# A change to a kernel

A Trainium2 kernel in Tile for eight cores. Each change is traced through the code before it is run; then its result is given, and at the end why.

## The inputs

From the reference program:

~~~python
D_MODEL = 1024
BATCH = 1
SEQ = 512
DEPTH = 2
GRID_W = 64
CTX_LEN = 256
N_MIXERS = 4
NORM_EPS = 1e-6
ROPE_THETA = 10000.0
HEAD_DIM = 64
BLOCK = 128
NEG_INF = -1e30
DIFF_HEADS = D_MODEL // (2 * HEAD_DIM)
DIFF_V_DIM = 2 * HEAD_DIM
DIFF_QK_WIDTH = 2 * DIFF_HEADS * HEAD_DIM
DIFF_V_WIDTH = DIFF_HEADS * DIFF_V_DIM
SHORT_CONV_W = 3
WIN_Q_HEADS = D_MODEL // HEAD_DIM
WIN_KV_HEADS = 4
WIN_GROUP = WIN_Q_HEADS // WIN_KV_HEADS
WINDOW = 128
SPAN = BLOCK + 2 * WINDOW
CONF_CONV_W = 31
D_FF = -(-(8 * D_MODEL) // (3 * 256)) * 256
kernel_name = "hybrid_interleaved_diffusion_block"
_drawn_inputs = setup_float32
def setup_float32(seed: int = 0) -> dict:
    key = jax.random.key(0)
    keys = iter(jax.random.split(key, 48))
    def nrm(shape, std):
        return jax.random.normal(next(keys), shape, jnp.float32) * std
    def gain(shape):
        return 1.0 + nrm(shape, 0.05)
    d = D_MODEL
    n_a, n_b, n_c, n_d = (_n_layers_of(k) for k in range(N_MIXERS))
    return {
        "x": nrm((BATCH, SEQ, d), 1.0),
        "c": nrm((BATCH, d), 1.0),
        "ctx": nrm((BATCH, CTX_LEN, d), 1.0),
        "c_ctx": nrm((d,), 1.0),
        "ada_w": nrm((DEPTH, d, 6 * d), 0.5 * d ** -0.5),
        "ada_b": nrm((DEPTH, 6 * d), 0.02),
        "norm1": gain((DEPTH, d)),
        "norm2": gain((DEPTH, d)),
        "ffn_w_gate_up": nrm((DEPTH, d, 2 * D_FF), d ** -0.5),
        "ffn_w_down": nrm((DEPTH, D_FF, d), D_FF ** -0.5),
        "diff_w_qkv": nrm((n_a, d, 2 * DIFF_QK_WIDTH + DIFF_V_WIDTH), d ** -0.5),
        "diff_w_o": nrm((n_a, DIFF_V_WIDTH, d), DIFF_V_WIDTH ** -0.5),
        "diff_q_norm": gain((n_a, HEAD_DIM)),
        "diff_k_norm": gain((n_a, HEAD_DIM)),
        "diff_lam_q1": nrm((n_a, HEAD_DIM), 0.1),
        "diff_lam_k1": nrm((n_a, HEAD_DIM), 0.1),
        "diff_lam_q2": nrm((n_a, HEAD_DIM), 0.1),
        "diff_lam_k2": nrm((n_a, HEAD_DIM), 0.1),
        "diff_subln": gain((n_a, DIFF_V_DIM)),
        "sc_w_in": nrm((n_b, d, 3 * d), d ** -0.5),
        "sc_conv_w": nrm((n_b, SHORT_CONV_W, d), SHORT_CONV_W ** -0.5),
        "sc_w_out": nrm((n_b, d, d), d ** -0.5),
        "win_w_qkv": nrm((n_c, d, (WIN_Q_HEADS + 2 * WIN_KV_HEADS) * HEAD_DIM), d ** -0.5),
        "win_w_o": nrm((n_c, d, d), d ** -0.5),
        "win_q_norm": gain((n_c, HEAD_DIM)),
        "win_k_norm": gain((n_c, HEAD_DIM)),
        "win_sink": nrm((n_c, WIN_Q_HEADS), 0.5),
        "cf_w_pw1": nrm((n_d, d, 2 * d), d ** -0.5),
        "cf_b_pw1": nrm((n_d, 2 * d), 0.01),
        "cf_dw_w": nrm((n_d, CONF_CONV_W, d), CONF_CONV_W ** -0.5),
        "cf_dw_b": nrm((n_d, d), 0.01),
        "cf_ln_g": gain((n_d, d)),
        "cf_ln_b": nrm((n_d, d), 0.01),
        "cf_w_pw2": nrm((n_d, d, d), d ** -0.5),
        "cf_b_pw2": nrm((n_d, d), 0.01),
    }
def setup_float32(seed=0):
    import zlib
    import numpy as np
    out = dict(_drawn_inputs(seed))
    spreads = {}
    factors = {'diff_q_norm': 8.0,
     'diff_k_norm': 8.0,
     'diff_lam_q1': 200.0,
     'diff_lam_k1': 3.383,
     'diff_lam_q2': 3.51,
     'diff_subln': 4.124,
     'norm2': 3.703}
    for name, (base, spread) in spreads.items():
        noise = np.random.default_rng([zlib.crc32(name.encode()), seed]).standard_normal(out[name].shape)
        drawn = base * np.exp(spread * noise) if base else spread * noise
        out[name] = jnp.asarray(drawn.astype(out[name].dtype))
    for name, factor in factors.items():
        out[name] = (out[name] * factor).astype(out[name].dtype)
    return out
def setup_inputs():
    return {k: jnp.asarray(v).astype(jnp.bfloat16) for k, v in setup_float32(0).items()}
~~~

## The kernel

This version passes the check below.

~~~python
from contextlib import ExitStack
import math
import numpy as np
import ml_dtypes
import concourse.bass as bass
from concourse import mybir
BF = mybir.dt.bfloat16
F32 = mybir.dt.float32
HF = mybir.dt.float16
ACT = mybir.ActivationFunctionType
ALU = mybir.AluOpType
AX = mybir.AxisListType
ENG = mybir.EngineType
NOSYNC = mybir.DependencyInfo(mybir.DependencyClass.NoSync, mybir.DependencyReason.DATA)
SYNC = mybir.DependencyInfo(mybir.DependencyClass.Sync, mybir.DependencyReason.DATA)
P = 128
NC = 8
GROUPS = [list(range(NC))]
EPS = 1e-6
LAM_INIT = 0.2
TAB_LE = "natural_log_exp_and_others"
TAB_SILU = "silu_and_others"
def input_shard_spec():
    return {"ffn_w_down": (None, ("core_a", "core_b", "hbm"), None)}
def _const_tables():
    m = np.zeros((P, 4, P), np.float32)
    m[:, 0] = np.eye(P)
    for i in range(P):
        if ((i % 64) // 16) % 2 == 0:
            m[i + 16, 1, i] = -1.0
        else:
            m[i - 16, 1, i] = 1.0
    m[:64, 2, :64] = 1.0
    m[64:, 2, 64:] = 1.0
    m[:, 3] = 1.0
    inv = 10000.0 ** (-np.arange(16, dtype=np.float64) / 16)
    ang = np.zeros((P, 64))
    for p in range(P):
        ang[p] = np.arange(64) * inv[p % 16]
    cs = np.stack([np.cos(ang), np.sin(ang)], axis=1).astype(np.float32)
    return m.astype(ml_dtypes.bfloat16), cs
def kernel(tc, ins, outs):
    with tc.manual_schedule(engines={ENG.PE, ENG.Activation, ENG.DVE}):
        _body(tc, ins, outs)
def _body(tc, ins, outs):
    nc = tc.nc
    out = outs[0]
    cm_np, ct_np = _const_tables()
    cm_d = nc.inline_tensor(cm_np, name="constmats")
    ct_d = nc.inline_tensor(ct_np, name="ropetab")
    es = ExitStack()
    sb = es.enter_context(tc.sbuf_pool(name="sb", bufs=1))
    pgs_ = [tc.psum_pool(name="pg", bufs=2)]
    pg = pgs_[0].__enter__()
    sp_cm = tc.sbuf_pool(name="sp", bufs=1)
    pools = [sp_cm.__enter__()]
    def T(shape, dt, name):
        return pools[0].tile(shape, dt, name=name, tag=name)
    def K(shape, dt, name):
        return sb.tile(shape, dt, name=name)
    def after(inst, prev, kind=NOSYNC):
        tc.add_manual_dep(inst.ins, prev.ins.name, kind, reason="order")
    gates = {}
    def gate(name, inst):
        for l in gates.get(name, ()):
            after(l, inst, SYNC)
    queue = []
    def ld(dst, src, win=None, lim=3):
        l = nc.sync.dma_start(out=dst, in_=src)
        if queue:
            after(l, queue[-1])
        if len(queue) >= lim:
            after(l, queue[-lim], SYNC)
        queue.append(l)
        if win:
            gates.setdefault(win, []).append(l)
        return l
    def kp(src):
        return src.rearrange("(k p) c -> p k c", p=P)
    xa = T([P, 6, 1024], BF, "xa")
    own = T([96, 1024], BF, "own")
    cm = K([P, 4, P], BF, "cm")
    ada0 = T([P, 8, 256], BF, "ada0")
    cr = T([16, P], BF, "cr")
    va = T([112, P], BF, "va")
    vb = T([21, P], BF, "vb")
    ct = T([P, 2, 64], F32, "ct")
    wqkv = T([P, 8, 384], BF, "wqkv")
    W = ins["diff_w_qkv"][0]
    xsrc = ins["x"][0].rearrange("(a p) c -> p a c", p=P)
    csrc = ins["ctx"][0].rearrange("(a p) c -> p a c", p=P)
    nc.sync.dma_start(out=cm[:], in_=cm_d[:])
    pid = nc.sync.partition_id()
    nc.scalar.dma_start(out=cr[0:8], in_=ins["c"][0].rearrange("(k p) -> k p", p=P))
    nc.scalar.dma_start(out=cr[8:16], in_=ins["c_ctx"][:].rearrange("(k p) -> k p", p=P))
    nc.scalar.dma_start(out=xa[:, 0:1, :], in_=xsrc[:, 0:1, :])
    nc.scalar.preload_act_table_set(TAB_LE)
    nc.scalar.dma_start(out=xa[:, 1:2, :], in_=xsrc[:, 1:2, :])
    nc.scalar.dma_start(out=ct[:], in_=ct_d[:])
    ld(own[0:64], ins["x"][0, bass.ds(pid * 64, 64), :], lim=99)
    ld(own[64:96], ins["ctx"][0, bass.ds(pid * 32, 32), :], lim=99)
    ld(ada0[:], kp(ins["ada_w"][0][:, bass.ds(pid * 256, 256)]), lim=99)
    nc.gpsimd.dma_start(out=va[0:16], in_=ins["norm1"].rearrange("l (k p) -> (l k) p", p=P))
    nc.gpsimd.dma_start(out=va[16:112], in_=ins["ada_b"].rearrange("l (k p) -> (l k) p", p=P))
    nc.gpsimd.dma_start(out=vb[0:16], in_=ins["norm2"].rearrange("l (k p) -> (l k) p", p=P))
    nc.gpsimd.dma_start(out=vb[16:17], in_=ins["diff_subln"][:])
    nc.gpsimd.dma_start(out=vb[17:18].rearrange("o (a c) -> o a c", a=2), in_=ins["diff_q_norm"][0:1, :].unsqueeze(1).broadcast_to([1, 2, 64]))
    nc.gpsimd.dma_start(out=vb[18:19].rearrange("o (a c) -> o a c", a=2), in_=ins["diff_k_norm"][0:1, :].unsqueeze(1).broadcast_to([1, 2, 64]))
    for j, n in enumerate(("diff_lam_q1", "diff_lam_q2", "diff_lam_k1", "diff_lam_k2")):
        nc.gpsimd.dma_start(out=vb[19 + j // 2:20 + j // 2, 64 * (j % 2):64 * (j % 2) + 64], in_=ins[n][0:1, :])
    for i in (2, 3):
        ld(xa[:, i:i + 1, :], xsrc[:, i:i + 1, :], lim=99)
    for i in range(2):
        ld(xa[:, 4 + i:5 + i, :], csrc[:, i:i + 1, :])
    def qk_cols(j):
        for m in range(2):
            c0 = (1 - j) * 128 + 64 * m
            ld(wqkv[:, :, c0:c0 + 64], kp(W[:, bass.ds(pid * 64 + (j * 1024 + m * 512), 64)]), lim=4)
    qk_cols(1)
    qk_cols(0)
    ld(wqkv[:, :, 256:384], kp(W[:, bass.ds(pid * 128 + 2048, 128)]), lim=4)
    vc = T([3, P], BF, "vc")
    ld(vc[:], ins["sc_conv_w"][0][:, bass.ds(pid * P, P)])
    ada1a = T([P, 8, 512], BF, "ada1a")
    for h in range(4):
        ld(ada1a[:, 2 * h:2 * h + 2, :], kp(ins["ada_w"][0][256 * h:256 * h + 256, bass.ds(pid * 512 + 2048, 512)]))
    wo = K([P, 8, 1024], BF, "wo")
    for h in range(8):
        ld(wo[:, h:h + 1, :], kp(ins["diff_w_o"][0][h * P:(h + 1) * P, :]))
    wgu, wd = [], []
    def load_gu(l, win=None):
        g = wgu[l]
        for j in range(4):
            for q in range(2):
                ld(g[:, 2 * j:2 * j + 2, q * 352:(q + 1) * 352],
                   kp(ins["ffn_w_gate_up"][l][256 * j:256 * j + 256, bass.ds(pid * 352 + q * 2816, 352)]), win)
    def load_d(l, win=None):
        for j in range(3):
            w = 96 if j == 2 else 128
            ld(wd[l][0:w, j, :], ins["ffn_w_down"][l][j * P:j * P + w, :], win)
    for l in range(2):
        wgu.append(K([P, 8, 704], BF, f"wgu{l}"))
        wd.append(K([P, 3, 1024], BF, f"wd{l}"))
    load_gu(0)
    ada1b = K([P, 8, 768], BF, "ada1b")
    for h in range(4):
        ld(ada1b[:, 2 * h:2 * h + 2, :], kp(ins["ada_w"][1][256 * h:256 * h + 256, bass.ds(pid * 768, 768)]))
    load_d(0)
    win = K([P, 8, 384], BF, "win")
    for q in range(2):
        for j in range(3):
            ld(win[:, 4 * q:4 * q + 4, j * 128:(j + 1) * 128], kp(ins["sc_w_in"][0][512 * q:512 * q + 512, bass.ds(pid * 128 + j * 1024, 128)]),
               "A" if (q, j) in ((1, 1), (1, 2)) else None)
    wout = K([P, 8, 1024], BF, "wout")
    for h in range(8):
        ld(wout[:, h:h + 1, :], kp(ins["sc_w_out"][0][h * P:(h + 1) * P, :]), "A")
    load_gu(1, "A")
    load_d(1, "B")
    ident, perm, bones, ones = (cm[:, j, :] for j in range(4))
    epst = K([P, 2], F32, "epst")
    nc.vector.memset(epst[:, 0:1], EPS)
    nc.vector.memset(epst[:, 1:2], -math.log(8.0))
    zz = K([P, 512], BF, "zz")
    nc.vector.memset(zz[:], 0.0)
    wp = [None]
    def warm(n, w=512, pw=None):
        if pw is None:
            pw = wp[0].tile([P, 512], F32, name="pw", tag="bk")
        for _ in range(n):
            nc.tensor.matmul(pw[:, 0:w], lhsT=zz[:, 0:P], rhs=zz[:, 0:w], start=True, stop=True)
    def gather(dst, src, pat="R p f -> S p R f"):
        with tc.collective(replica_groups=GROUPS, shared_outs=[dst], sems=1) as cc:
            (s,) = cc.sems
            inc = cc.remote_dma_broadcast_einops(dst, src, remote_sem=s, repeat=pat)
            cc.wait_inc(s, inc, acquire=[dst])
            return cc.last_trigger
    with tc.psum_pool(name="pa", bufs=4) as pa:
        wp[0] = pa
        def bank(name, dt=F32, shape=None, pool=None):
            return (pool or pa).tile(shape or [P, 512], dt, name=name, tag="bk")
        warm(3)
        cs = T([P, 2, 8, 64], F32, "cs")
        exps = []
        for p0 in (0, 32, 64, 96):
            sl = slice(p0, p0 + 32)
            if p0 % 64 == 0:
                src = ct[sl, :, 0:8].unsqueeze(3).broadcast_to([32, 2, 8, 64])
            else:
                src = ct[sl].unsqueeze(2).broadcast_to([32, 2, 8, 64])
            exps.append((cs[sl], src))
        cos, sin = (cs[:, j].rearrange("p r c -> p (r c)") for j in range(2))
        xT = T([P, 8, 512], BF, "xT")
        xcT = T([P, 8, 256], HF, "xcT")
        mA_s = T([P, 4], F32, "mA_s")
        rw_s = T([3, 96], HF, "rw_s")
        rwg = T([3, 8, 96], HF, "rwg")
        mA = T([P, 8, 4], F32, "mA")
        ew = T([3, P], BF, "ew")
        sel = T([3, 1], BF, "sel")
        e2 = T([96, 3], HF, "e2")
        br = [T([3, P], HF, f"br{j}") for j in range(3)]
        nc.vector.memset(ew[:], 64.0 * EPS)
        nc.vector.memset(ew[0:2], 0.0)
        nc.vector.memset(sel[:], 0.0)
        nc.vector.memset(sel[0:2], 1.0)
        nc.vector.memset(e2[:], 0.0)
        for t in br:
            nc.vector.memset(t[:], 0.0)
        pvc = bank("pvc", BF, [P, 1024])
        nc.tensor.transpose(pvc[:, 0:16], cr[:], ident[0:16, 0:16])
        e16 = T([P, 16], F32, "e16")
        nc.scalar.activation(e16[:], pvc[:, 0:16], ACT.Exp, scale=-1.0)
        nc.vector.tensor_scalar(out=e16[:], in0=e16[:], scalar1=1.0, scalar2=None, op0=ALU.add)
        nc.vector.reciprocal(e16[:], e16[:])
        cT = T([P, 2, 8], HF, "cT")
        nc.vector.tensor_tensor(out=cT[:].rearrange("p a k -> p (a k)"), in0=pvc[:, 0:16], in1=e16[:], op=ALU.mult)
        def flip(i, eng):
            px = bank("px", BF, [P, 8, P])
            for k in range(8):
                nc.tensor.transpose(px[:, k, :], xa[:, i, k * P:(k + 1) * P], ident)
            eng(xT[:, :, i * P:(i + 1) * P], px[:])
        flip(0, nc.vector.tensor_copy)
        flip(1, nc.vector.tensor_copy)
        warm(1)
        ss = T([96, 2], F32, "ss")
        junk = T([96, 1024], BF, "junk")
        nc.scalar.activation(junk[:], own[:], ACT.Square, accum_out=ss[:, 0:1])
        nc.scalar.activation(ss[:, 0:1], ss[:, 0:1], ACT.Ln, bias=epst[0:96, 0:1], scale=1.0 / 1024)
        nc.scalar.activation(e2[0:64, 0:1], ss[0:64, 0:1], ACT.Exp, scale=0.5)
        nc.scalar.activation(e2[64:96, 1:2], ss[64:96, 0:1], ACT.Exp, scale=0.5)
        nc.scalar.activation(e2[:, 2:3], ss[:, 0:1], ACT.Exp, scale=1.0)
        prow = bank("prow")
        nc.tensor.matmul(prow[0:3, 0:96], lhsT=e2[:], rhs=ident[0:96, 0:96], start=True, stop=True)
        nc.scalar.copy(rw_s[:], prow[0:3, 0:96])
        pm = bank("pm")
        for j in range(2):
            for k in range(8):
                nc.tensor.matmul(pm[:, 2 * j:2 * j + 2], lhsT=ada0[:, k, j * 128:(j + 1) * 128], rhs=cT[:, :, k],
                                 start=(k == 0), stop=(k == 7))
        nc.vector.tensor_copy(mA_s[:], pm[:, 0:4])
        warm(1)
        with tc.collective(replica_groups=GROUPS, shared_outs=[mA[:], rwg[:]], sems=2) as cc:
            for j, (dst, src) in enumerate(((mA, mA_s), (rwg, rw_s))):
                inc = cc.remote_dma_broadcast_einops(dst[:], src[:], remote_sem=cc.sems[j], repeat="R p f -> S p R f")
                cc.wait_inc(cc.sems[j], inc, acquire=[dst[:]])
        pv = bank("pv", BF, [P, 1024])
        nc.tensor.transpose(pv[:, 0:112], va[:], ident[0:112, 0:112])
        vaT = K([P, 112], F32, "vaT")
        nc.vector.tensor_copy(vaT[:], pv[:, 0:112])
        n1T, abT = vaT[:, 0:16], vaT[:, 16:112]
        for dst, src in exps:
            nc.gpsimd.tensor_copy(dst, src)
        warm(1)
        flip(2, nc.scalar.copy)
        flip(3, nc.vector.tensor_copy)
        warm(1)
        mAv = mA[:, :, 0:4].rearrange("p r (j c) -> p r j c", c=2)
        sh1 = T([P, 4, 2, 2], HF, "sh1")
        S1 = T([P, 4, 2, 2], F32, "S1")
        def ab(src):
            return src.rearrange("p (r j) -> p r j", j=2).unsqueeze(3).broadcast_to([P, 4, 2, 2])
        nc.vector.tensor_tensor(out=S1[:], in0=mAv[:, 4:8], in1=ab(abT[:, 8:16]), op=ALU.add)
        nc.vector.scalar_tensor_tensor(out=S1[:], in0=S1[:], scalar=1.0, in1=ab(n1T[:, 0:8]), op0=ALU.add, op1=ALU.mult)
        nc.vector.tensor_tensor(out=sh1[:], in0=mAv[:, 0:4], in1=ab(abT[:, 0:8]), op=ALU.add)
        for h in range(2):
            px = bank("px", BF, [P, 4, 256])
            for k in range(4):
                for i in range(2):
                    nc.tensor.transpose(px[:, k, i * P:(i + 1) * P], xa[:, 4 + i, (4 * h + k) * P:(4 * h + k + 1) * P], ident)
            for k in range(4 * h, 4 * h + 4):
                S = S1[:, k // 2, k % 2, 1:2]
                if h:
                    nc.scalar.activation(xcT[:, k, :], px[:, k % 4, :], ACT.Copy, scale=S)
                else:
                    nc.vector.tensor_scalar(out=xcT[:, k, :], in0=px[:, k % 4, :], scalar1=S, scalar2=None, op0=ALU.mult)
        pv2 = bank("pv2", BF, [P, 1024])
        nc.tensor.transpose(pv2[:, 0:21], vb[:], ident[0:21, 0:21])
        vbT = K([P, 21], F32, "vbT")
        nc.vector.tensor_copy(vbT[:], pv2[:, 0:21])
        vcT = K([P, 3], F32, "vcT")
        n2T = vbT[:, 0:16]
        subT, qnT, knT, cwT = vbT[:, 16:17], vbT[:, 17:18], vbT[:, 18:19], vcT[:]
        warm(2)
        Wl = T([P, 8, 384], HF, "Wl")
        def fold(eng, dst, lo, k, c):
            S = S1[:, k // 2, k % 2, c:c + 1]
            if eng is nc.scalar:
                nc.scalar.activation(dst, wqkv[:, k, lo:lo + 128], ACT.Copy, scale=S)
            else:
                eng.tensor_scalar(out=dst, in0=wqkv[:, k, lo:lo + 128], scalar1=S, scalar2=None, op0=ALU.mult)
        kT = T([P, 768], HF, "kT")
        qTs = [T([P, 256], HF, "qTa"), T([P, 256], HF, "qTb")]
        def kstep(pq, w, c0, k, src, n=512, lo=0):
            nc.tensor.matmul(pq[:, 0:n], lhsT=w[:, k, c0:c0 + 128], rhs=src[:, k, lo:lo + n], start=(k == 0), stop=False)
        def rows(lo, hi):
            return rwg[:, lo // 64:hi // 64, 0:64] if lo < 512 else rwg[:, :, 64:96]
        def v3(ap, lo):
            return ap.rearrange("p (r t) -> p r t", t=64 if lo < 512 else 32)
        def shift(pq, j, lo, hi):
            nc.tensor.matmul(v3(pq[:, 0:hi - lo], lo), lhsT=br[j][:], rhs=rows(lo, hi), start=False, stop=True)
        bcs = [T([P, 2], HF, f"bcs{j}") for j in range(3)]
        pbs = {}
        def brow(j):
            pbs[j] = p_ = bank("pbr")
            for k in range(8):
                nc.tensor.matmul(p_[:, 0:2], lhsT=wqkv[:, k, j * 128:(j + 1) * 128], rhs=sh1[:, k // 2, k % 2, :], start=(k == 0), stop=(k == 7))
            nc.scalar.copy(bcs[j][:], p_[:, 0:2])
        def brow2(j):
            nc.tensor.matmul(pbs[j][0:2, 128:256], lhsT=bcs[j][:], rhs=ident, start=True, stop=True)
            nc.scalar.copy(br[j][0:2, :], pbs[j][0:2, 128:256])
        brow(0)
        for k in range(8):
            fold(nc.vector, Wl[:, k, 0:128], 0, k, 0)
        for k in (4, 5):
            fold(nc.scalar, Wl[:, k, 128:256], 128, k, 0)
        pqk = pg.tile([P, 1024], F32, name="pqk", tag="S")
        for k in range(8):
            kstep(pqk, Wl, 0, k, xT)
            if k == 5:
                brow2(0)
        shift(pqk, 0, 0, 512)
        sqk = T([P, 512], BF, "sqk")
        nc.scalar.activation(sqk[:], pqk[:, 0:512], ACT.Square)
        pqc = pg.tile([P, 1024], F32, name="pqc", tag="S")
        brow(1)
        for k in range(8):
            kstep(pqc, wqkv, 0, k, xcT, 256)
            if k == 5:
                brow2(1)
        shift(pqc, 0, 512, 768)
        brow(2)
        lam = K([P, 8], F32, "lam")
        lq = T([P, 2], F32, "lq")
        onef = T([P, P], F32, "onef")
        nc.gpsimd.memset(onef[:], 1.0)
        nc.gpsimd.memset(lq[:], 0.0)
        for j in range(2):
            sl = slice(64 * j, 64 * j + 64)
            nc.gpsimd.tensor_tensor(out=lq[sl, j:j + 1], in0=vbT[sl, 19:20], in1=vbT[sl, 20:21], op=ALU.mult)
        nlam, Li, nlL, epsL = lam[:, 2:3], lam[:, 4:5], lam[:, 5:6], lam[:, 6:7]
        g08 = K([P, 1], F32, "g08")
        def lam_ops():
            nc.vector.scalar_tensor_tensor(out=nlam, in0=lam[:, 1:2], scalar=-LAM_INIT, in1=lam[:, 0:1], op0=ALU.add, op1=ALU.subtract)
            nc.vector.scalar_tensor_tensor(out=lam[:, 3:4], in0=nlam, scalar=-1.0, in1=nlam, op0=ALU.mult, op1=ALU.max)
            nc.vector.tensor_scalar(out=lam[:, 3:4], in0=lam[:, 3:4], scalar1=1.0, scalar2=None, op0=ALU.max)
            nc.vector.reciprocal(Li, lam[:, 3:4])
            nc.vector.tensor_tensor(out=nlL, in0=nlam, in1=Li, op=ALU.mult)
            nc.vector.scalar_tensor_tensor(out=epsL, in0=Li, scalar=EPS, in1=Li, op0=ALU.mult, op1=ALU.mult)
            nc.vector.tensor_scalar(out=g08[:], in0=subT, scalar1=1.0 - LAM_INIT, scalar2=None, op0=ALU.mult)
        def head_sq(pq, lo, n, nm):
            sq = T([P, n], BF, "sq" + nm)
            nc.scalar.activation(sq[:], pq[:, lo:lo + n], ACT.Square)
            return sq
        def head_uv(pq, lo, n, gain, nm, tlo=0):
            u = T([P, n], HF, "u" + nm)
            v = T([P, n], HF, "v" + nm)
            for t, tab in ((u, cos), (v, sin)):
                nc.vector.scalar_tensor_tensor(out=t[:], in0=pq[:, lo:lo + n], scalar=gain, in1=tab[:, tlo:tlo + n], op0=ALU.mult, op1=ALU.mult)
            return u, v
        def head_sum(lo, n, nm, sq):
            pss = bank("pss" + nm)
            nc.tensor.matmul(v3(pss[:, 0:n], lo), lhsT=ew[:], rhs=rows(lo, lo + n), start=True, stop=False)
            nc.tensor.matmul(pss[:, 0:n], lhsT=bones, rhs=sq[:], start=False, stop=True)
            return pss
        def head_r(n, nm, pss, bias):
            r = T([P, n], F32, "r" + nm)
            nc.scalar.activation(r[:], pss[:, 0:n], ACT.Ln, scale=1.0 / 64)
            nc.scalar.activation(r[:], r[:], ACT.Exp, scale=-0.5, bias=bias)
            return r
        def head_rope(n, nm, uv):
            pr = bank("pr" + nm)
            nc.tensor.matmul(pr[:, 0:n], lhsT=ident, rhs=uv[0][:], start=True, stop=False)
            nc.tensor.matmul(pr[:, 0:n], lhsT=perm, rhs=uv[1][:], start=False, stop=True)
            return pr
        rt = T([P, 6], F32, "rt")
        rwt = T([3, 768], HF, "rwt")
        nc.gpsimd.tensor_copy(v3(rwt[:, 0:512], 0), rows(0, 512))
        nc.gpsimd.tensor_copy(v3(rwt[:, 512:768], 512), rows(512, 768))
        for k in range(4):
            fold(nc.vector, Wl[:, k, 128:256], 128, k, 0)
        for k in (6, 7):
            fold(nc.gpsimd, Wl[:, k, 128:256], 128, k, 0)
        for k in range(8):
            fold(nc.gpsimd, Wl[:, k, 256:384], 256, k, 0)
        sqc = head_sq(pqc, 0, 256, "c")
        pssk = head_sum(0, 512, "k", sqk)
        pqa = bank("pqa")
        for k in range(8):
            kstep(pqa, Wl, 128, k, xT, 256, 0)
        shift(pqa, 1, 0, 256)
        uvk = head_uv(pqk, 0, 512, knT, "k")
        rk = head_r(512, "k", pssk, 0.0)
        sq0 = head_sq(pqa, 0, 256, "qa")
        uv0 = head_uv(pqa, 0, 256, qnT, "qa")
        pssc = head_sum(512, 256, "c", sqc)
        rc = head_r(256, "c", pssc, 0.0)
        prk = head_rope(512, "k", uvk)
        pss0 = head_sum(0, 256, "qa", sq0)
        r0_ = head_r(256, "qa", pss0, epst[:, 1:2])
        brow2(2)
        pr0 = head_rope(256, "qa", uv0)
        nc.vector.tensor_tensor(out=kT[:, 0:512], in0=prk[:], in1=rk[:], op=ALU.mult)
        nc.vector.scalar_tensor_tensor(out=kT[:, 512:768], in0=pqc[:, 0:256], scalar=knT, in1=rc[:], op0=ALU.mult, op1=ALU.mult)
        nc.vector.tensor_tensor(out=qTs[0][:], in0=pr0[:, 0:256], in1=r0_[:], op=ALU.mult)
        cTk = K([P, 8], HF, "cTk")
        nc.gpsimd.tensor_copy(cTk[:], cT[:, 0, :])
        mB_s = T([P, 4], F32, "mB_s")
        mB = K([P, 8, 4], F32, "mB")
        spools = [pg, pg]
        scount = [0]
        def stile(nm, dt=F32):
            p_ = spools[scount[0] % 3]
            scount[0] += 1
            return p_.tile([P, 1024 if dt is F32 else 2048], dt, name=nm, tag="S")
        st = {}
        def s_mm(i, m):
            if m == 0:
                st[i] = dict(sm=T([P, 8], F32, f"sm{i}"), dd=T([P, 2, P], BF, f"dd{i}"), e=[], S=[])
            S = stile("S")
            st[i]["S"].append(S)
            for lo, hi in ((0, 512), (512, 768)):
                nc.tensor.matmul(S[:, lo:hi], lhsT=qTs[i // 2][64 * m:64 * m + 64, (i % 2) * P:(i % 2 + 1) * P], rhs=kT[64 * m:64 * m + 64, lo:hi],
                                 start=True, stop=True)
        def s_max(i, m):
            nc.vector.tensor_reduce(out=st[i]["sm"][:, m:m + 1], in_=st[i]["S"][m][:, 0:768], axis=AX.X, op=ALU.max, negate=True)
        def s_exp(i, m):
            sm = st[i]["sm"]
            e = T([P, 768], BF, f"e{i % 3}_{m}")
            nc.scalar.activation(e[:], st[i]["S"][m][:, 0:768], ACT.Exp, bias=sm[:, m:m + 1], scale=1.0, accum_out=sm[:, 2 + m:3 + m])
            st[i]["e"].append(e)
        pl = bank("pl")
        for i in range(6):
            nc.tensor.matmul(pl[:, 256 + i:257 + i], lhsT=rwt[:, i * P:(i + 1) * P], rhs=sel[:], start=True, stop=True)
        nc.tensor.matmul(pl[:, 264:266], lhsT=onef[:], rhs=lq[:], start=True, stop=True)
        nc.scalar.activation(lam[:, 0:2], pl[:, 264:266], ACT.Exp)
        nc.vector.reciprocal(rt[:], pl[:, 256:262])
        pmm = bank("pmm")
        for j in range(4):
            for k in range(8):
                nc.tensor.matmul(pmm[:, 64 * j:64 * j + 64], lhsT=ada1a[:, k, j * 128:(j + 1) * 128],
                                 rhs=cT[:, 0, k:k + 1].broadcast_to([P, 64]), start=(k == 0), stop=(k == 7))
        lam_ops()
        s_mm(0, 0)
        s_max(0, 0)
        s_mm(0, 1)
        s_max(0, 1)
        nc.scalar.copy(mB_s[:], pmm[:, 0:256].rearrange("p (j o) -> p j o", o=64)[:, :, 0])
        gather(mB[:], mB_s[:])
        s_exp(0, 0)
    oTn = K([P, 512], BF, "oTn")
    oall = K([P, 8, 64], BF, "oall")
    mB1 = K([P, 8, 6], F32, "mB1")
    nag0 = [K([P, 8, 2, 64], BF, f"nag0{q}") for q in range(4)]
    nag0r = K([P, 8, 64], F32, "nag0r")
    mod0 = K([P, 4, 8], F32, "mod0")
    S2a = K([P, 8], F32, "S2a")
    sh2a = K([P, 8], HF, "sh2a")
    h0 = K([P, 8, 64], F32, "h0")
    dw = K([P, 3, P], BF, "dw")
    b0 = K([P, 8], F32, "b0")
    mB1_s = K([P, 6], F32, "mB1_s")
    COLS = [(0, 128), (128, 256), (256, 352)]
    GU = [(352 * h + c0, 352 * h + c1) for h in range(2) for c0, c1 in COLS]
    def col_mm(pb_, w, tiles, sh, n=64):
        for j, (c0, c1) in enumerate(tiles):
            for k in range(8):
                nc.tensor.matmul(pb_[0:c1 - c0, n * j:n * j + n], lhsT=w[:, k, c0:c1], rhs=sh[:, k:k + 1].broadcast_to([P, n]),
                                 start=(k == 0), stop=(k == 7))
    def col_take(pb_, n, b, w=64):
        cols = pb_[:, 0:6 * w].rearrange("p (j o) -> p j o", o=w)[:, :, 0]
        if n == 6:
            for lo in (0, 3):
                nc.vector.tensor_copy(b[:, lo:lo + 2], cols[:, lo:lo + 2])
                nc.vector.tensor_copy(b[0:96, lo + 2:lo + 3], cols[0:96, lo + 2:lo + 3])
        else:
            nc.vector.tensor_copy(b[:, 0:n], cols[:, 0:n])
    ro = T([P, 512], F32, "ro")
    osq = T([P, 256], BF, "osq")
    osqb = T([P, 256], BF, "osqb")
    with tc.psum_pool(name="pb", bufs=1, reuse_waits="tile") as pb, tc.psum_pool(name="pb1", bufs=1, reuse_waits="tile") as pb1:
        def scores(i, m):
            s_mm(i, m)
            s_max(i, m)
            s_exp(i, m)
        def weights(i):
            sm = st[i]["sm"]
            nc.vector.reciprocal(sm[:, 4:6], sm[:, 2:4])
            for mm in range(2):
                (nc.gpsimd if mm and i < 3 else nc.vector).tensor_scalar(out=st[i]["dd"][:, mm, :], in0=ident, scalar1=sm[:, 4 + mm:5 + mm],
                                        scalar2=(Li if mm == 0 else nlL), op0=ALU.mult, op1=ALU.mult)
        def combine(i):
            pt = st[i]["pt"] = stile("pt")
            for kt in range(6):
                for m in range(2):
                    nc.tensor.matmul(pt[:, kt * P:(kt + 1) * P], lhsT=st[i]["e"][m][:, kt * P:(kt + 1) * P], rhs=st[i]["dd"][:, m, :],
                                     start=(m == 0), stop=(m == 1))
            st[i]["at"] = T([P, 6, P], BF, f"at{i}")
        def evac(i, eng):
            eng(st[i]["at"][:].rearrange("p k q -> p (k q)"), st[i]["pt"][:, 0:768])
        def values(i):
            po = vbank if i < 2 else py
            for kt in range(6):
                nc.tensor.matmul(po[:, 256 + i % 2 * P:384 + i % 2 * P], lhsT=vv[:, kt, :], rhs=st[i]["at"][:, kt, :],
                                 start=(kt == 0), stop=(kt == 5))
        def onorm1(lo, hi):
            po = (vbank if lo == 0 else py)[:, 256:512]
            nc.scalar.activation(osqb[:] if lo else osq[:, 0:256], po, ACT.Square)
            if lo:
                st["pos"] = pos = stile("pos")
                nc.tensor.matmul(pos[:, 0:256], lhsT=ones, rhs=osq[:, 0:256], start=True, stop=True)
                nc.tensor.matmul(pos[:, 512:768], lhsT=ones, rhs=osqb[:], start=True, stop=True)
        def onorm2(lo, hi):
            po, pos = (vbank if lo == 0 else py)[:, 256:512], st["pos"][:, 2 * lo:2 * lo + 256]
            nc.scalar.activation(ro[:, lo:hi], pos, ACT.Ln, bias=epsL, scale=1.0 / 128)
            nc.scalar.activation(ro[:, lo:hi], ro[:, lo:hi], ACT.Exp, scale=-0.5)
            nc.vector.scalar_tensor_tensor(out=oTn[:, lo:hi], in0=po, scalar=g08[:, 0:1], in1=ro[:, lo:hi], op0=ALU.mult, op1=ALU.mult)
        py = pb1.tile([P, 512], F32, name="py", tag="py")
        vv = T([P, 6, P], BF, "vv")
        def vproj(lo, hi):
            for i in range(lo, hi):
                src, o = (xT, 0) if i < 4 else (xcT, 4)
                w = (Wl if i < 4 else wqkv)[:, :, 256:384]
                d = pvv[:, i * P:(i + 1) * P] if i < 4 else py[:, (i - 4) * P:(i - 3) * P]
                for k in range(8):
                    nc.tensor.matmul(d, lhsT=src[:, k, (i - o) * P:(i - o + 1) * P], rhs=w[:, k, :], start=(k == 0), stop=False)
                nc.tensor.matmul(d, lhsT=rwt[:, i * P:(i + 1) * P], rhs=br[2][:], start=False, stop=True)
        spools.append(pb)
        s_mm(1, 0)
        s_max(1, 0)
        for k in range(8):
            kstep(py, Wl, 128, k, xT, 256, 256)
        shift(py, 1, 256, 512)
        sq1 = head_sq(py, 0, 256, "qb")
        s_exp(0, 1)
        uv1 = head_uv(py, 0, 256, qnT, "qb", 256)
        pvv = pb1.tile([P, 512], F32, name="pvv", tag="pt")
        vproj(0, 1)
        s_mm(1, 1)
        s_max(1, 1)
        nc.tensor.matmul(v3(py[:, 256:512], 256), lhsT=ew[:], rhs=rows(256, 512), start=True, stop=False)
        nc.tensor.matmul(py[:, 256:512], lhsT=bones, rhs=sq1[:], start=False, stop=True)
        r1 = T([P, 256], F32, "rqb")
        nc.scalar.activation(r1[:], py[:, 256:512], ACT.Ln, scale=1.0 / 64)
        nc.scalar.activation(r1[:], r1[:], ACT.Exp, scale=-0.5, bias=epst[:, 1:2])
        s_exp(1, 0)
        nc.vector.tensor_tensor(out=mod0[:].rearrange("p b c -> p (b c)"), in0=mB[:].rearrange("p r j -> p (r j)"), in1=abT[:, 16:48], op=ALU.add)
        nc.vector.scalar_tensor_tensor(out=S2a[:], in0=mod0[:, 2, :], scalar=1.0, in1=n2T[:, 0:8], op0=ALU.add, op1=ALU.mult)
        nc.vector.tensor_copy(sh2a[:], mod0[:, 1, :])
        vproj(1, 2)
        for h in range(2):
            nc.tensor.matmul(py[:, 0:256], lhsT=ident if h == 0 else perm, rhs=uv1[h][:], start=(h == 0), stop=(h == 1))
        nc.vector.tensor_tensor(out=qTs[1][:], in0=py[:, 0:256], in1=r1[:], op=ALU.mult)
        weights(0)
        s_exp(1, 1)
        vproj(2, 3)
        s_mm(2, 0)
        s_max(2, 0)
        s_mm(2, 1)
        s_max(2, 1)
        vproj(3, 4)
        s_exp(2, 0)
        weights(1)
        s_mm(3, 0)
        vproj(4, 6)
        s_exp(2, 1)
        for i in range(6):
            src = pvv[:, i * P:(i + 1) * P] if i < 4 else py[:, (i - 4) * P:(i - 3) * P]
            if i > 1:
                nc.scalar.activation(vv[:, i, :], src, ACT.Copy, scale=rt[:, i:i + 1])
            else:
                nc.vector.tensor_scalar(out=vv[:, i, :], in0=src, scalar1=rt[:, i:i + 1], scalar2=None, op0=ALU.mult)
        s_max(3, 0)
        s_mm(3, 1)
        weights(2)
        s_max(3, 1)
        combine(0)
        s_exp(3, 0)
        evac(0, nc.vector.tensor_copy)
        s_exp(3, 1)
        col_mm(py, wgu[0], GU, sh2a, 32)
        vbank = pb1.tile([P, 512], F32, name="vbank", tag="pt")
        combine(1)
        weights(3)
        evac(1, nc.scalar.copy)
        combine(2)
        evac(2, nc.scalar.copy)
        combine(3)
        values(0)
        col_take(py, 6, b0, 32)
        evac(3, nc.scalar.copy)
        values(1)
        values(2)
        onorm1(0, 256)
        values(3)
        onorm1(256, 512)
        onorm2(0, 256)
        pxo = stile("pxo", BF)
        for k in range(8):
            nc.tensor.transpose(pxo[:, k * 64:(k + 1) * 64], own[0:64, k * P:(k + 1) * P], ident[0:64, 0:64])
        nc.tensor.transpose(pxo[:, 512:515], vc[:], ident[0:3, 0:3])
        pbm = stile("pbm")
        onorm2(256, 512)
        for j in range(6):
            for k in range(8):
                nc.tensor.matmul(pbm[:, 512 + 64 * j:576 + 64 * j], lhsT=ada1b[:, k, j * 128:(j + 1) * 128],
                                 rhs=cTk[:, k:k + 1].broadcast_to([P, 64]), start=(k == 0), stop=(k == 7))
        nc.vector.tensor_copy(h0[:].rearrange("p k t -> p (k t)"), pxo[:, 0:512])
        nc.vector.tensor_copy(vcT[:], pxo[:, 512:515])
        nc.vector.tensor_copy(mB1_s[:], pbm[:, 512:896].rearrange("p (j o) -> p j o", o=64)[:, :, 0])
        for j in range(3):
            nc.gpsimd.tensor_scalar(out=dw[:, j, :], in0=ident, scalar1=vcT[:, j:j + 1], scalar2=1.0, op0=ALU.mult, op1=ALU.mult)
    sp_cm.__exit__(None, None, None)
    pools[0] = es.enter_context(tc.sbuf_pool(name="sl", bufs=1, reuse_waits="tile"))
    pgs_[0].__exit__(None, None, None)
    pg = es.enter_context(tc.psum_pool(name="pg2", bufs=2, reuse_waits="tile"))
    pf = es.enter_context(tc.psum_pool(name="pf", bufs=6, reuse_waits="tile"))
    wp[0] = pg
    def fb(name, dt=F32, shape=None):
        return pf.tile(shape or [P, 512], dt, name=name, tag="bk")
    PAIRS = [(0, 2), (2, 4), (4, 6), (6, 8)]
    DOWN = [(0, 3), (3, 5), (5, 7), (7, 8)]
    def piece_of(k, pieces):
        return next((q, k - lo) for q, (lo, hi) in enumerate(pieces) if k < hi)
    AG = "R p f -> S p R f"
    def send(dst, src, sem, a2a=False):
        kw = dict(rearrange="R p S f -> S p R f") if a2a else dict(repeat=AG)
        return box[0].remote_dma_broadcast_einops(dst, src, remote_sem=sem, **kw)
    def flat(t):
        return t[:].rearrange("p r f t -> p r (f t)")
    class Spread:
        def __init__(self, nm, h, S, dst, rdst, sems, pieces):
            self.h, self.S, self.dst, self.rdst, self.sems, self.pieces = h, S, dst, rdst, sems, pieces
            self.sq = T([P, 8, 64], BF, "nsq")
            self.a = [T([P, hi - lo, 64], BF, f"na{hi - lo}{q}") for q, (lo, hi) in enumerate(pieces)]
            self.r = T([P, 64], F32, "nr")
            self.n = 0
        def rhs(self, k):
            q, i = piece_of(k, self.pieces)
            return self.dst[q][:, :, i, :]
        def piece(self, q):
            lo, hi = self.pieces[q]
            nc.vector.tensor_tensor(out=self.a[q][:], in0=self.h[:, lo:hi, :], in1=self.S[:, lo:hi].unsqueeze(2).broadcast_to([P, hi - lo, 64]), op=ALU.mult)
            nc.scalar.activation(self.sq[:, lo:hi, :], self.h[:, lo:hi, :], ACT.Square)
            inc = send(flat(self.dst[q]), self.a[q][:].rearrange("p f t -> p (f t)"), self.sems[q])
            box[0].wait_inc(self.sems[q], inc, acquire=[flat(self.dst[q])])
        def add(self, q):
            if q == 0:
                self.pss = pg.tile([P, 512], F32, name="nss", tag="bk")
            for k in range(*self.pieces[q]):
                nc.tensor.matmul(self.pss[:, 0:64], lhsT=ones, rhs=self.sq[:, k, :], start=(self.n == 0), stop=(self.n == 7))
                self.n += 1
        def close(self):
            nc.scalar.activation(self.r[:], self.pss[:, 0:64], ACT.Ln, bias=epst[:, 0:1], scale=1.0 / 1024)
            nc.scalar.activation(self.r[:], self.r[:], ACT.Exp, scale=-0.5)
            inc = send(self.rdst[:], self.r[:], self.sems[4])
            self.trigger = box[0].last_trigger
            box[0].wait_inc(self.sems[4], inc, acquire=[self.rdst[:]])
            self.rall = self.rdst[:].rearrange("p r t -> p (r t)")
    def out_proj(w, act_in, hin, gate_, hn, sp_):
        for q in range(4):
            py = fb("py", shape=[P, 2, 64])
            for j, f in enumerate(range(*PAIRS[q])):
                for k in range(8):
                    nc.tensor.matmul(py[:, j, :], lhsT=w[:, k, f * P:(f + 1) * P], rhs=act_in[:, k, :], start=(k == 0), stop=(k == 7))
            for j, f in enumerate(range(*PAIRS[q])):
                nc.vector.scalar_tensor_tensor(out=hn[:, f, :], in0=py[:, j, :], scalar=gate_[:, f:f + 1],
                                               in1=hin[:, f, :], op0=ALU.mult, op1=ALU.add)
            sp_.piece(q)
            if q in (1, 2):
                sp_.add(q - 1)
    def col_bias(w, tiles, sh, nm):
        pb_ = fb("pbias")
        col_mm(pb_, w, tiles, sh)
        b = T([P, 8], F32, "bias" + nm)
        col_take(pb_, len(tiles), b)
        return b
    def ffn(l, sp_, bias, g2, rcv, rsems, fin, mid, between):
        pgs = [fb(f"pgu{j}") for j in range(6)]
        act = []
        def mmu(j, ks):
            c0, c1 = GU[j]
            for k in ks:
                nc.tensor.matmul(pgs[j][0:c1 - c0, :], lhsT=wgu[l][:, k, c0:c1], rhs=sp_.rhs(k),
                                 start=(k == 0), stop=(k == 7))
        for n, j in enumerate((0, 3, 1, 4, 2, 5)):
            mmu(j, range(0, 2))
            if n == 0:
                sp_.add(2)
            if n == 1:
                sp_.add(3)
                sp_.close()
                gate("A" if l == 0 else "C", sp_.trigger)
                nc.scalar.preload_act_table_set(TAB_SILU)
        for j in (0, 3, 1, 4, 2, 5):
            mmu(j, range(2, 8))
        rall = sp_.rall
        for j in range(3):
            w = COLS[j][1] - COLS[j][0]
            t = T([P, 512], F32, f"tg{j % 2}")
            nc.vector.tensor_tensor(out=t[0:w], in0=pgs[j][0:w], in1=rall[0:w], op=ALU.mult)
            sg = T([P, 512], BF, f"sg{j}")
            nc.scalar.activation(sg[0:w], t[0:w], ACT.Silu, bias=bias[0:w, j:j + 1])
            u = T([P, 512], F32, f"tu{j % 2}")
            nc.vector.tensor_tensor(out=u[0:w], in0=pgs[3 + j][0:w], in1=rall[0:w], op=ALU.mult)
            a = T([P, 512], BF, f"act{j}")
            nc.vector.scalar_tensor_tensor(out=a[0:w], in0=u[0:w], scalar=bias[0:w, 3 + j:4 + j], in1=sg[0:w], op0=ALU.add, op1=ALU.mult)
            act.append((a, w))
        if l == 0:
            nc.scalar.preload_act_table_set(TAB_LE)
        mid()
        snd = [T([P, 8, hi - lo, 64], BF, f"snd{q}") for q, (lo, hi) in enumerate(DOWN)]
        def mm(pd, ft, j, cols=slice(0, 512), dst=slice(0, 512)):
            a, w = act[j]
            nc.tensor.matmul(pd[:, dst], lhsT=wd[l][0:w, j, ft * P:(ft + 1) * P], rhs=a[0:w, cols], start=(j == 0), stop=(j == 2))
        def evac(pd, ft, eng, s0=0, n=8):
            q, i = piece_of(ft, DOWN)
            dst = snd[q][:, s0:s0 + n, i, :]
            src = pd[:, 0:n * 64].rearrange("p (s t) -> p s t", s=n)
            if eng is nc.scalar:
                nc.scalar.activation(dst, src, ACT.Copy, scale=g2[:, ft:ft + 1])
            else:
                nc.vector.tensor_scalar(out=dst, in0=src, scalar1=g2[:, ft:ft + 1], scalar2=None, op0=ALU.mult)
        def summed(q):
            n = DOWN[q][1] - DOWN[q][0]
            pr = fb("prs", shape=[P, n, 64])
            for r in range(8):
                nc.tensor.matmul(pr[:], lhsT=ident, rhs=rcv[q][:, r, :, :], start=(r == 0), stop=(r == 7))
            return pr
        pds = [pg.tile([P, 512], F32, name="pd", tag="bk") for _ in range(2)] + [fb("pd") for _ in range(2)]
        for j in range(2):
            for ft in range(4):
                mm(pds[ft], ft, j)
        for ft in range(8):
            if ft < 4:
                pd = pds[ft]
                mm(pd, ft, 2)
            elif ft < 7:
                pd = fb("pd")
                for j in range(3):
                    mm(pd, ft, j)
            if ft < 7:
                evac(pd, ft, nc.vector if ft % 2 == 0 else nc.scalar)
            else:
                halves = [fb("pd") for _ in range(2)]
                for h in range(2):
                    for j in range(3):
                        mm(halves[h], ft, j, slice(256 * h, 256 * h + 256), slice(0, 256))
                    evac(halves[h], ft, (nc.scalar, nc.vector)[h], 4 * h, 4)
            q, i = piece_of(ft, DOWN)
            if ft + 1 == DOWN[q][1]:
                inc = send(flat(rcv[q]), snd[q][:].rearrange("p s f t -> p s (f t)"), rsems[q], True)
                box[0].wait_inc(rsems[q], inc, acquire=[flat(rcv[q])])
        for q in range(4):
            between(q)
            fin(q, summed(q))
    box = [None]
    def fresh(pool, nm, pieces):
        return ([pool([P, 8, hi - lo, 64], BF, f"{nm}{q}") for q, (lo, hi) in enumerate(pieces)], pool([P, 8, 64], F32, f"{nm}r"))
    mod1 = K([P, 6, 8], F32, "mod1")
    S1b = K([P, 8], F32, "S1b")
    S2b = K([P, 8], F32, "S2b")
    shb = K([P, 2, 8], HF, "shb")
    h1 = K([P, 8, 64], F32, "h1")
    with tc.collective(replica_groups=GROUPS, shared_outs=[oall[:], mB1[:]] + [flat(t) for t in nag0], sems=6) as cc:
        box[0] = cc
        inc = send(oall[:], oTn[:].rearrange("p (s t) -> p s t", s=8), cc.sems[0], True)
        cc.wait_inc(cc.sems[0], inc, acquire=[oall[:]])
        inc = send(mB1[:], mB1_s[:], cc.sems[5])
        cc.wait_inc(cc.sems[5], inc, acquire=[mB1[:]])
        sp0 = Spread("0", h1, S2a, nag0, nag0r, cc.sems[1:5] + [None], PAIRS)
        out_proj(wo, oall, h0, mod0[:, 0, :], h1, sp0)
    nc.vector.tensor_tensor(out=mod1[:].rearrange("p b c -> p (b c)"), in0=mB1[:].rearrange("p r j -> p (r j)"), in1=abT[:, 48:96], op=ALU.add)
    nc.vector.scalar_tensor_tensor(out=S1b[:], in0=mod1[:, 1, :], scalar=1.0, in1=n1T[:, 8:16], op0=ALU.add, op1=ALU.mult)
    nc.vector.scalar_tensor_tensor(out=S2b[:], in0=mod1[:, 4, :], scalar=1.0, in1=n2T[:, 8:16], op0=ALU.add, op1=ALU.mult)
    for j, src in enumerate((0, 3)):
        nc.vector.tensor_copy(shb[:, j, :], mod1[:, src, :])
    rcv0 = [T([P, 8, hi - lo, 64], BF, f"rcv0{q}") for q, (lo, hi) in enumerate(DOWN)]
    rcv1 = [T([P, 8, hi - lo, 64], BF, f"rcv1{q}") for q, (lo, hi) in enumerate(DOWN)]
    nag1, nag1r = fresh(T, "nag1", DOWN)
    nag2, nag2r = fresh(T, "nag2", PAIRS)
    gall = T([P, 8, 64], BF, "gall")
    oas = [T([64, 8, (hi - lo) * P], BF, f"oa{q}") for q, (lo, hi) in enumerate(DOWN)]
    h2 = K([P, 8, 64], F32, "h2")
    h3 = K([P, 8, 64], F32, "h3")
    outs_ = [flat(t) for t in rcv0 + rcv1 + nag1 + nag2] + [nag0r[:], nag1r[:], nag2r[:], gall[:]] + [t[:] for t in oas]
    with tc.collective(replica_groups=GROUPS, shared_outs=outs_, sems=24) as cc:
        box[0] = cc
        sm_ = cc.sems
        sp0.sems[4] = sm_[23]
        sp1 = Spread("1", h2, S1b, nag1, nag1r, sm_[4:9], DOWN)
        bcv = []
        def mid0():
            bcv.append(col_bias(win, [(0, 128), (128, 256), (256, 384)], shb[:, 0, :], "c"))
        def fin0(q, pr):
            lo, hi = DOWN[q]
            nc.vector.tensor_tensor(out=h2[:, lo:hi, :], in0=pr[:], in1=h1[:, lo:hi, :], op=ALU.add)
            sp1.piece(q)
            if q:
                sp1.add(q - 1)
        pcv = []
        def mmc(j, ks):
            for k in ks:
                nc.tensor.matmul(pcv[j][:], lhsT=win[:, k, j * P:(j + 1) * P], rhs=sp1.rhs(k), start=(k == 0), stop=(k == 7))
        def between0(q):
            if q == 3:
                pcv.extend(fb(f"pcv{j}") for j in range(3))
                for j in (1, 2):
                    mmc(j, range(0, 3))
        ffn(0, sp0, b0, mod0[:, 3, :], rcv0, sm_[0:4], fin0, mid0, between0)
        bcv = bcv[0]
        mmc(1, range(3, 5))
        sp1.add(3)
        sp1.close()
        gate("B", sp1.trigger)
        mmc(2, range(3, 5))
        mmc(1, range(5, 8))
        mmc(2, range(5, 8))
        mmc(0, range(0, 8))
        rall = sp1.rall
        tcv = T([P, 512], F32, "tcv")
        nc.vector.tensor_tensor(out=tcv[:], in0=pcv[1][:], in1=rall, op=ALU.mult)
        csb = T([P, 512], F32, "csb")
        nc.scalar.activation(csb[:], tcv[:], ACT.Identity, bias=bcv[:, 1:2])
        tuv = T([P, 512], F32, "tuv")
        nc.vector.tensor_tensor(out=tuv[:], in0=pcv[2][:], in1=rall, op=ALU.mult)
        cu = T([P, 514], BF, "cu")
        nc.vector.memset(cu[:, 0:1], 0.0)
        nc.vector.memset(cu[:, 513:514], 0.0)
        nc.vector.scalar_tensor_tensor(out=cu[:, 1:513], in0=tuv[:], scalar=bcv[:, 2:3], in1=csb[:], op0=ALU.add, op1=ALU.mult)
        tb = T([P, 512], F32, "tb")
        nc.vector.tensor_tensor(out=tb[:], in0=pcv[0][:], in1=rall, op=ALU.mult)
        gg = T([P, 512], BF, "gg")
        for hf in range(2):
            c = slice(256 * hf, 256 * hf + 256)
            pcc = fb("pcc")
            for j in range(3):
                nc.tensor.matmul(pcc[:, 0:256], lhsT=dw[:, j, :], rhs=cu[:, 256 * hf + j:256 * hf + j + 256], start=(j == 0), stop=(j == 2))
            nc.vector.scalar_tensor_tensor(out=gg[:, c], in0=tb[:, c], scalar=bcv[:, 0:1], in1=pcc[:, 0:256], op0=ALU.add, op1=ALU.mult)
        inc = send(gall[:], gg[:].rearrange("p (s t) -> p s t", s=8), sm_[9], True)
        cc.wait_inc(sm_[9], inc, acquire=[gall[:]])
        b1 = col_bias(wgu[1], GU, shb[:, 1, :], "1")
        sp2 = Spread("2", h3, S2b, nag2, nag2r, sm_[10:15], PAIRS)
        out_proj(wout, gall, h2, mod1[:, 2, :], h3, sp2)
        hb = K([P, 8, 64], BF, "hb")
        obs = [T([64, (hi - lo) * P], BF, f"ob{q}") for q, (lo, hi) in enumerate(DOWN)]
        oinc = []
        def out_piece(q):
            pot = fb("pot", BF, [P, 1024])
            lo, hi = DOWN[q]
            for k in range(lo, hi):
                nc.tensor.transpose(pot[0:64, (k - lo) * P:(k - lo + 1) * P], hb[:, k, :], ident)
            (nc.vector.tensor_copy if q % 2 else nc.scalar.copy)(obs[q][:], pot[0:64, 0:(hi - lo) * P])
            oinc.append(send(oas[q][:], obs[q][:], sm_[19 + q]))
        def fin1(q, pr):
            lo, hi = DOWN[q]
            nc.vector.tensor_tensor(out=hb[:, lo:hi, :], in0=pr[:], in1=h3[:, lo:hi, :], op=ALU.add)
            out_piece(q)
        def between1(q):
            pass
        ffn(1, sp2, b1, mod1[:, 5, :], rcv1, sm_[15:19], fin1, lambda: None, between1)
        for q in range(4):
            cc.wait_inc(sm_[19 + q], oinc[q], acquire=[oas[q][:]])
    for q, (lo, hi) in enumerate(DOWN):
        nc.sync.dma_start(out=out[0, :, lo * P:hi * P].rearrange("(r t) c -> t r c", r=8), in_=oas[q][:])
    es.close()
~~~

## The check

Each version is built for the chip and then run in the instruction-level simulator with its race detector on. The run must end, and the outputs must be finite and agree with the reference within bounds. A version can fail by a data race, a semaphore race, a deadlock, NaN or inf, wrong values, a read of memory that it has not written, or a refusal by the build. The simulator fills memory that was never written with NaN and refuses most reads of bytes that still belong to an earlier tile. Tile gives a tile its slot at its first write; tiles of one tag take their slots in the order in which the code first writes them, while other ready work may be reordered; a deadlock over slots is found when the kernel is built. The race detector takes semaphore waits and drains, with what follows from them, as order. Queue order serves between TensorE's matmuls and transposes, except in the row-tile case below; on another engine it does not order a compute instruction's write after an earlier compute instruction's read, whatever the distance. It also counts as data races, when nothing orders them, two engines on one PSUM bank and 32-partition quadrant, reads included; two matmuls from different row tiles of one tiling mode into one bank and quadrant; and two Pool instructions in which different Q7 cores both read or both write the same 16 partitions, the cores being counted from each operand's start partition. A wait on an engine's compute instruction covers its earlier compute instructions. Most reads of SBUF or PSUM bytes last written under another tensor's name are refused, padding included.

## Change 1, to the kernel above

~~~diff
--- before.py
+++ after.py
@@ -4,6 +4,7 @@
 import ml_dtypes
 import concourse.bass as bass
 from concourse import mybir
+from concourse.libnrt import get_dma_mask_from_physical, logical_to_physical_core_id, CoreAddress
 BF = mybir.dt.bfloat16
 F32 = mybir.dt.float32
 HF = mybir.dt.float16
@@ -843,14 +844,12 @@
         out_proj(wout, gall, h2, mod1[:, 2, :], h3, sp2)
         hb = K([P, 8, 64], BF, "hb")
         obs = [T([64, (hi - lo) * P], BF, f"ob{q}") for q, (lo, hi) in enumerate(DOWN)]
-        oinc = []
         def out_piece(q):
             pot = fb("pot", BF, [P, 1024])
             lo, hi = DOWN[q]
             for k in range(lo, hi):
                 nc.tensor.transpose(pot[0:64, (k - lo) * P:(k - lo + 1) * P], hb[:, k, :], ident)
             (nc.vector.tensor_copy if q % 2 else nc.scalar.copy)(obs[q][:], pot[0:64, 0:(hi - lo) * P])
-            oinc.append(send(oas[q][:], obs[q][:], sm_[19 + q]))
         def fin1(q, pr):
             lo, hi = DOWN[q]
             nc.vector.tensor_tensor(out=hb[:, lo:hi, :], in0=pr[:], in1=h3[:, lo:hi, :], op=ALU.add)
@@ -858,8 +857,16 @@
         def between1(q):
             pass
         ffn(1, sp2, b1, mod1[:, 5, :], rcv1, sm_[15:19], fin1, lambda: None, between1)
-        for q in range(4):
-            cc.wait_inc(sm_[19 + q], oinc[q], acquire=[oas[q][:]])
+        for arm in tc.SwitchCoreId([ENG.Pool], n=128):
+            me = arm.logical % NC
+            chip = [logical_to_physical_core_id(arm.logical - me + r, 0) for r in range(NC)]
+            to = CoreAddress.from_physical(chip[0])
+            masks = [get_dma_mask_from_physical(c, chip[0]) for c in chip]
+            for q in range(4):
+                cc.remote_dma(oas[q][:, me, :], obs[q][:], remote_sem=sm_[19 + q], pid=to.pnc, routing_id=to.rid, dma_engine_mask=masks[me])
+            if me == 0:
+                for q in range(4):
+                    cc.wait_inc(sm_[19 + q], sum(m.bit_count() for m in masks), acquire=[oas[q][:]])
     for q, (lo, hi) in enumerate(DOWN):
         nc.sync.dma_start(out=out[0, :, lo * P:hi * P].rearrange("(r t) c -> t r c", r=8), in_=oas[q][:])
     es.close()
~~~

### Trace

1. The diff, hunk by hunk.
 - Hunk 1 imports `get_dma_mask_from_physical`, `logical_to_physical_core_id` and `CoreAddress`. It touches no memory.
 - Hunk 2 removes `oinc = []` and the line `oinc.append(send(oas[q][:], obs[q][:], sm_[19 + q]))`, the broadcast that wrote all eight blocks of every core's `oas[q]`.
 - Hunk 3 removes four waits on `sm_[19]` to `sm_[22]` and adds a `tc.SwitchCoreId([ENG.Pool], n=128)` loop. Each arm issues four `cc.remote_dma` calls from `obs[q][:]` to `oas[q][:, me, :]` on one destination core. The four waits remain only under `if me == 0`.
 - The four last output DMAs are unchanged.

2. Shapes of the new sends. `DOWN` is (0,3), (3,5), (5,7), (7,8), so `obs[q]` is [64, 384], [64, 256], [64, 256], [64, 128]. `oas[q]` is [64, 8, 384] and so on, and `oas[q][:, me, :]` with `me` an integer 0..7 has the same shape as `obs[q]`. For me=0 block 0 is written, for me=3 block 3, for me=7 block 7. The blocks are disjoint and stay inside the tile. Source and destination are both SBUF, so the DMA has a route. No shape fault.

3. Where do the sends go? For logical core 5, `me` is 5 and `chip` lists logical 0 to 7. For logical core 13, `me` is 5 and `chip` lists logical 8 to 15. In both, `to = CoreAddress.from_physical(chip[0])` is the group's first core, and `pid=to.pnc, routing_id=to.rid` name only that. There is no loop over destinations. Core 0 of the group thus receives eight blocks for each q, its own included; cores 1 to 7 receive none.

4. Are the sources ready? `obs[q]` is written by `(nc.vector.tensor_copy if q % 2 else nc.scalar.copy)(obs[q][:], ...)` in `out_piece(q)`, called by `fin1` for q = 0..3 inside `ffn`. The switch follows `ffn` in the code, so all four are traced before any send reads them. Dependency tracking on the tile `obs[q]` orders send after copy. Each `obs[q]` has its own tag, so nothing rewrites one. This closes.

5. Semaphore counts on core 0. The sender uses `masks[me]`, and the wait asks for `sum(m.bit_count() for m in masks)`. If a remote DMA raises the semaphore once for each engine of its mask, the eight senders add exactly that sum. The Trainium skill's page on DMA says that each participating engine's last descriptor is an ordered +1 that lands after that engine's data, and that only the full count means all has landed. The wait asks for the full total, so no partial set of senders can meet it. `sm_[19 + q]` for q = 0..3 is 19..22, within `sems=24`; 0..3, 4..8, 9, 10..14, 15..18 and 23 have other uses, so no semaphore is shared. How `remote_dma` counts inside the library is not printed; the arithmetic agrees with itself.

6. Could core 0 hang? All eight cores run their arm with the same four sends, so each of its four waits gets eight contributions. Cores 1 to 7 have no wait of this kind. Nothing printed makes a cycle. Whether the builder takes a wait in only some arms is not shown and is not used for the verdict.

7. Space and PSUM. No tile is added. `pot` still takes a `bk` bank in `pf`, and its readers are unchanged.

8. Waits removed along with the block. Formerly every core did `cc.wait_inc(sm_[19 + q], oinc[q], acquire=[oas[q][:]])` after a broadcast to every core. Now that pairing exists only for me = 0. What reads `oas` afterwards?
 - `nc.sync.dma_start(out=out[0, :, lo * P:hi * P]..., in_=oas[q][:])`, for q = 0..3. It stands outside both the switch and the collective, with no condition on the core, so all eight cores execute it.

9. Who writes those bytes on core 3? `oas` is made by `T([64, 8, (hi - lo) * P], BF, f"oa{q}")` and appears only in `outs_`, the `remote_dma` destination, the wait and the output DMA. No local memset or copy writes it. Core 3's own send writes block 3 of core 0's `oas`, not of its own. So on core 3 all four tiles stay unwritten by any instruction of any core, and the first output DMA reads the whole of `oas[0]`, 64 × 8 × 384 elements. The same holds for cores 1, 2, 4, 5, 6 and 7. Could being in `shared_outs` stand for a write? It names destinations of remote data; nothing printed puts data there.

10. What is in the bytes? At that time `pools[0]` is the pool `sl`, opened after `sp_cm.__exit__`, so it takes the space that `sp` gave up.
 - `sp` per partition: `xa` 12 KiB, `wqkv` 6, `ada1a` 8, `xT` 8, `ada0`, `xcT` and `cs` 4 each, `Wl` 6, the `e` tiles 9, the `at` tiles 6, and many smaller ones, about 90 KiB in all.
 - `sl`: `rcv0`, `rcv1`, `nag1` and `nag2` 8 KiB each, `oas` 6 + 4 + 4 + 2 = 16 KiB, `snd` 8, and the FFN and convolution temporaries about 20, about 80 KiB or so in all.
 
 With `sl` laid where `sp` was, `oas` most likely covers bytes last written as `sp` tiles. A read there under the name `oa0` is refused. Should part of it fall on bytes never written, that is still a read of memory that was not written.

11. Could this remain unseen because only core 0's output matters? Even if the comparison took core 0's `out` alone, the DMA on cores 1 to 7 still executes in the simulator, and the refusal comes from the read itself. A harness that simulates or watches one core only would miss it, but no printed line says so.

12. On core 0 the final DMA reads all eight blocks after `acquire=[oas[q][:]]`, so its values should equal the earlier ones. Its order after the arm rests on Tile's treatment of the switch. No race is visible on cores 1 to 7, as there is no writer to race with.

13. Weighing. Shapes, sources and semaphore totals close. The one fault that follows from the printed lines is the unconditional output DMA on cores 1 to 7, reading `oas` tiles that only core 0 is sent. It occurs on every schedule. The likely form is a refused read of stale or unwritten bytes. What remains for a pass is a check that looks at core 0 only and lets the other reads by, and an unprinted refusal by the builder is possible but not supported.

Verdict before the run: it reads memory that it has not written, or goes out of bounds (chance of passing: 22 in 100).

### Result

The version read memory that it had not written, or went out of bounds.

~~~text
concourse.bass_interp.WorkerFailure: Worker process crashed during simulation: 3 (exit code 1), 4 (exit code 1), 5 (exit code 1), 6 (exit code 1), 7 (exit code 1), 8 (exit code 1)
Worker 3 raised RuntimeError: Attempt to read data for sbuf tensor oa0_1134 (id: 148) accessed memory that's potentially conflicting with
- xT_221 (line 59, id: 28)
(The other workers' errors are in this exception's `raised`, and on stderr.)
~~~

## Trying a fix

Steps 8 and 9 found this: worker 3's read of `oa0_1134` is the unconditional output DMA on a core that receives nothing, over bytes of `xT_221`. The repair has to confine all four output DMAs to the arms with `me == 0`, on their engine, Pool.

~~~diff
--- before.py
+++ after.py
@@ -868,5 +868,5 @@
                 for q in range(4):
                     cc.wait_inc(sm_[19 + q], sum(m.bit_count() for m in masks), acquire=[oas[q][:]])
-    for q, (lo, hi) in enumerate(DOWN):
-        nc.sync.dma_start(out=out[0, :, lo * P:hi * P].rearrange("(r t) c -> t r c", r=8), in_=oas[q][:])
+                    lo, hi = DOWN[q]
+                    nc.gpsimd.dma_start(out=out[0, :, lo * P:hi * P].rearrange("(r t) c -> t r c", r=8), in_=oas[q][:])
     es.close()
~~~

Only the receiving core now reads `oas`, and each DMA waits for its arm's announced count. The sends precede the waits, and no other core waits for core 0's output, so no cycle appears. No tile is added. The risks are a builder refusal of a Pool DMA with such a wait inside an arm, a remote count unlike the mask sum, and a check that wants `out` from every core. The last weighs most. Chance of passing: 66 in 100.

The patched version passed the check.

The run confirms that core 0's reads inside its own arm pass (the patched version was not run on a chip). It cures the fault: the seven other cores no longer read `oas`. It gives up the sync queue for the output DMAs and the full `out` that those cores stored before change 1. "has to confine all four output DMAs to the arms" is too strong: a core condition around the loop after the join is another place.

## Why change 1 failed

A wait or its padded count orders a read but puts no data in the buffer; that takes a send to the reading core or a write on it. Before the change, `send(oas[q][:], obs[q][:], sm_[19 + q])` pushed to every core, and every core's `acquire` held the output loop. On a chip the failing version's seven other cores would store leftover SBUF bytes in their own `out`, while core 0's output stays right (not run).

The trace in hindsight. The forecast was right. Steps 8 and 9 decided it, and step 10 foresaw the refused read of an `sp` tile. Its totals are about a tenth low: by the printed shapes `sp` comes to about 98 KiB and `sl` to about 90, which leaves its conclusion standing. Step 6 wrongly takes `wait_inc` for a wait that core 0 executes: by default `wait_inc` executes nothing and holds no engine, it holds later uses of `oas`; the total still has to arrive. Its "Cores 1 to 7 have no wait of this kind" holds inside their arms but misses the join: arms may announce different totals, the join pads the lower ones, and a use of `oas` after the join is held for the largest on every core. That also settles its doubt about a wait in only some arms, and step 12's about the order after the arm. Step 5 rested on a guess about how `remote_dma` counts; the patched version's pass supports the sum. The doubt in step 11 is settled: the other cores are simulated too, since six workers crashed and the one error printed is this refusal, and the patched version, which stores from core 0 only, passes.

To carry over. When a broadcast to all cores becomes a send to one, check every later read of the destination buffer: each must be limited to the core that still receives the data, or its bytes must be written on the reading core in another way.
